# A change to a kernel

A Trainium2 kernel in Tile. Each change is traced through the code before it is run; then its result is given, and at the end why.

## The inputs

From the reference program:

~~~python
D_MODEL = 1024
BATCH = 1
SEQ = 1024
DEPTH = 2
N_META = 16
BLOCK_Q = 128
N_A_LAYERS = DEPTH // 2
N_B_LAYERS = DEPTH - N_A_LAYERS
SB_HEADS = 16
SB_HEAD_DIM = D_MODEL // SB_HEADS
DIFF_HEADS = 8
DIFF_QK_DIM = D_MODEL // DIFF_HEADS // 2
DIFF_V_DIM = 2 * DIFF_QK_DIM
ROPE_DIM = DIFF_QK_DIM // 4
ROPE_THETA = 500000.0
D_FF = 4 * D_MODEL
EPS = 1e-6
kernel_name = "yoco_stickbreak_diffattn_hybrid"
_drawn_inputs = setup_inputs
def setup_inputs(seed: int = 0) -> dict:
    key = jax.random.key(seed)
    ks = jax.random.split(key, 20)
    nrm = jax.random.normal
    f32 = jnp.float32
    def w(k, shape, fan_in):
        return nrm(k, shape, f32) * fan_in ** -0.5
    def gain(k, shape):
        return 1.0 + 0.05 * nrm(k, shape, f32)
    return {
        "x": nrm(ks[0], (BATCH, SEQ, D_MODEL), f32),
        "meta_tokens": nrm(ks[1], (N_META, D_MODEL), f32),
        "a_norm_g": gain(ks[2], (N_A_LAYERS, D_MODEL)),
        "a_w_qkv": w(ks[3], (N_A_LAYERS, D_MODEL, 3 * D_MODEL), D_MODEL),
        "a_w_o": w(ks[4], (N_A_LAYERS, D_MODEL, D_MODEL), D_MODEL),
        "kv_norm_g": gain(ks[5], (D_MODEL,)),
        "kv_w": w(ks[6], (D_MODEL, DIFF_HEADS * (2 * DIFF_QK_DIM + DIFF_V_DIM)), D_MODEL),
        "kv_k_norm_g": gain(ks[7], (2, DIFF_QK_DIM)),
        "b_norm_g": gain(ks[8], (N_B_LAYERS, D_MODEL)),
        "b_w_q": w(ks[9], (N_B_LAYERS, D_MODEL, DIFF_HEADS * 2 * DIFF_QK_DIM), D_MODEL),
        "b_q_norm_g": gain(ks[10], (N_B_LAYERS, 2, DIFF_QK_DIM)),
        "b_lambda": 0.1 * nrm(ks[11], (N_B_LAYERS, 4, DIFF_QK_DIM), f32),
        "b_subln_g": gain(ks[12], (N_B_LAYERS, DIFF_V_DIM)),
        "b_w_o": w(ks[13], (N_B_LAYERS, DIFF_HEADS * DIFF_V_DIM, D_MODEL), DIFF_HEADS * DIFF_V_DIM),
        "mlp_norm_g": gain(ks[14], (DEPTH, D_MODEL)),
        "mlp_w_in": w(ks[15], (DEPTH, D_MODEL, D_FF), D_MODEL),
        "mlp_w_out": w(ks[16], (DEPTH, D_FF, D_MODEL), D_FF),
    }
def setup_inputs(seed=0):
    import zlib
    import numpy as np
    out = dict(_drawn_inputs(seed))
    spreads = {}
    factors = {'kv_k_norm_g': 5.485, 'b_norm_g': 6.253, 'b_q_norm_g': 4.932, 'b_subln_g': 3.261}
    for name, (base, spread) in spreads.items():
        noise = np.random.default_rng([zlib.crc32(name.encode()), seed]).standard_normal(out[name].shape)
        drawn = base * np.exp(spread * noise) if base else spread * noise
        out[name] = __import__('jax').numpy.asarray(drawn.astype(out[name].dtype))
    for name, factor in factors.items():
        out[name] = (out[name] * factor).astype(out[name].dtype)
    return out
~~~

## The kernel

This version passes the check below. Parts that the changes do not touch are left out, as marked.

~~~python
import math
from contextlib import ExitStack
import concourse.bass as bass
import concourse.tile as tile
from concourse import mybir
from concourse._compat import with_exitstack
F32 = mybir.dt.float32
F32R = mybir.dt.float32r
BF16 = mybir.dt.bfloat16
AF = mybir.ActivationFunctionType
ALU = mybir.AluOpType
AX = mybir.AxisListType
PSUM = bass.MemoryType.PSUM
DRAM = bass.MemoryType.DRAM
P = 128
NM = 16
SEQ = 1024
T = NM + SEQ
D = 1024
KT = D // P
FF = 4 * D
# ... lines 22 to 25 left out
EPS = 1e-6
# ... lines 27 to 29 left out
NMF = 3
# ... lines 31 to 69 left out
def kernel_body(ctx: ExitStack, tc: tile.TileContext, inp, out):
# ... lines 71 to 73 left out
    def pool(name, bufs=1, stack=ctx, **kw):
# ... lines 75 to 105 left out
    def evac(o, i, ps=True, scale=None):
# ... lines 107 to 110 left out
        elif scale is None:
# ... lines 112 to 115 left out
    def scopy(o, i):
# ... lines 117 to 122 left out
        elif e == "v":
# ... lines 124 to 132 left out
    def mm(o, l, r, start, stop, **kw):
        return nc.tensor.matmul(o, lhsT=l, rhs=r, start=start, stop=stop, **kw)
    def tr(o, i, ident):
        return nc.tensor.transpose(out=o, in_=i, identity=ident)
    def pin(ins):
        tc.keep_in_program_order(ins)
    const = pool("const")
    dr = pool("dr", space=DRAM)
    cst = const.tile([P, C_D1], F32, name="cst")
    nc.sync.dma_start(out=cst, in_=inp["cst"][:, :C_D1])
    idf = cst[:, C_ID:C_ID + P]
    idr = const.tile([P, P], F32R, name="idr")
    nc.vector.tensor_copy(out=idr, in_=idf)
    idb = const.tile([P, 3, P], BF16, name="idb")
    nc.vector.tensor_copy(out=idb[:, 0, :], in_=idf)
    ones = const.tile([P, P], F32, name="ones")
    nc.gpsimd.memset(ones, 1.0)
    epst = const.tile([P, 1], F32, name="epst")
    nc.gpsimd.memset(epst, EPS)
    gains = const.tile([P, 48], F32, name="gains")
# ... lines 153 to 157 left out
    y_d = dr.tile([SEQ, D], F32, name="y_d")
    gqk = const.tile([P, 4, HD], F32, name="gqk")
# ... lines 160 to 162 left out
    nlam = const.tile([P, 1], F32, name="nlam")
    rsx = const.tile([P, 9], F32, name="rsx")
    BL = ((1, 2, 3, 0), (4, 5, 6), (7, 8))
# ... lines 166 to 168 left out
    def rstd_from(acc, n, pp, tp, r, tag):
        ps = pp.tile([P, 512], F32, tag="mm", name=f"rs_{tag}")
        mm(ps[:, :n], ones, acc, True, True)
        act(r, ps[:, :n], AF.Sqrt, scale=1.0 / D, bias=epst)
# ... lines 173 to 187 left out
    def mm3(ps, wh, wl, xh, xl, first, last):
        mm(ps, wh, xh, first, False)
        mm(ps, wh, xl, False, False)
        mm(ps, wl, xh, False, last)
# ... lines 192 to 206 left out
    def spans(lo, n):
        return [(c, max(lo, c0) - c0, min(lo + n, c0 + m) - max(lo, c0)) for c, (c0, m) in enumerate(CH)
# ... lines 209 to 217 left out
    def scores(pp, qa, qb, kk, n, msk, tag, wide):
        for c0, np_, w in score_pieces(n, wide):
            ps = pp.tile([P, 2 if wide else 1, 512], F32, tag="sc", name=f"sc_{tag}_{c0}")
            for j in range(np_):
# ... lines 222 to 224 left out
                mm(ps[:, j, :wp], qa, kk[:, s:s + wp], True, False, skip_group_check=True)
                mm(ps[:, j, :wp], qb, kk[:, s:s + wp], False, not diag, skip_group_check=True)
                if diag:
                    mm(ps[:, j, w - P:w], idb[:, 0, :], idb[:, msk, :], False, True, skip_group_check=True)
# ... lines 229 to 255 left out
    def put_o(sp, o, k, g, O):
        if O:
            done = 0
            for c, a, n in spans(NM + 256 * g, 256):
                src, s = o[:, done:done + n], slice(a, a + n)
# ... lines 261 to 294 left out
    with ExitStack() as st:
# ... lines 296 to 306 left out
        def proj_items(p):
# ... lines 308 to 316 left out
            def make(part):
                w = wts[part] = {}
                def load_w():
                    if p == 0 and first_w:
                        ws = first_w.pop(0)
                    else:
                        ws = pw.tile([P, KT, P], F32, tag="ws", bufs=2, name=f"ws{p}_{part}")
                        nc.sync.dma_start(out=ws, in_=wsrc[:, part * D + p * P:part * D + (p + 1) * P].rearrange("(k q) n -> q k n", q=P))
# ... lines 325 to 329 left out
                def item(c):
# ... lines 331 to 344 left out
                    if part < 2:
                        for h in range(2):
                            r = slice(h * HD, (h + 1) * HD)
# ... lines 348 to 362 left out
            def v_item():
                hi, lo, c, c0, n = later.pop(0)
# ... lines 365 to 394 left out
        def unit(p, h, g):
# ... lines 396 to 401 left out
            for bi in range(2):
                i = 2 * g + 1 + bi
                n = NM + P * i
                q = slice(bi * P, (bi + 1) * P)
# ... lines 406 to 415 left out
        def unit_av(p, h, g, w, fill):
# ... lines 417 to 421 left out
            def product(j, hi, lo):
                vs = d["v"][:, j, h].rearrange("q l e -> q (l e)")
                mm(acc, vs, hi, j == 1, False)
                mm(acc, vs, lo, False, False)
            weigh(sp, ps_tr, w, g, tag, zm, product, lambda z: mm(acc, d["vm"][:, h, :], z, False, True), fill)
# ... lines 427 to 433 left out
        def meta_scores(p, h):
            d = pair[p]
            ps = ps_av.tile([P, 256], F32, tag="av", name=f"zq{p}_{h}")
            mm(ps[:NM, :], d["qm", h], d["k2", h][:, 0:256], True, False)
            qb = swapped(d["qm", h], NM, "qbm", f"{p}_{h}")
            mm(ps[:NM, :], qb, d["k2", h][:, 0:256], False, True)
            nc.vector.tensor_scalar(out=zq[:, 2 * p + h, :], in0=ps[:NM, 0:NM], scalar1=rsa[0:NM, 0, 0:1], scalar2=None, op0=ALU.mult)
        def meta_queries():
# ... lines 442 to 460 left out
            for gr in range(2):
# ... lines 462 to 469 left out
                for l in range(2):
                    mm(ps[:, :P], vb, wb[:, l].rearrange("p h q -> p (h q)"), l == 0, l == 1)
# ... lines 472 to 481 left out
        CHV = [(c, 0, n) for c, (_, n) in enumerate(CH)]
# ... lines 483 to 498 left out
        def pump(t, need=()):
            while stream and (stream[0][0] < t or not done.issuperset(need)):
                _, q, i = stream.pop(0)
                if q is None:
                    i()
                    continue
# ... lines 505 to 532 left out
        def tokens(b):
# ... lines 534 to 536 left out
            xt = xbuf[-1][:n, b % 2, :D]
            nc.sync.dma_start(out=xt, in_=x_in[(b - 1) * P:b * P, :] if b else inp["meta_tokens"])
            if b in WLD:
                part = (1, 0, 2)[len(first_w)]
                first_w.append(pw.tile([P, KT, P], F32, tag="ws", bufs=2, name=f"ws0_{b}"))
                nc.sync.dma_start(out=first_w[-1], in_=wsrc[:, part * D:part * D + P].rearrange("(k q) n -> q k n", q=P))
            sq = sp.tile([P, T], F32, tag="kp", bufs=2, name=f"sq{b}")
            act(sq[:n, :D], xt, AF.Square, accum_out=rsa[:n, 0, b:b + 1])
            return xt
        def put_x(b, xt):
            n = P if b else NM
            t0 = NM + P * (b - 1) if b else 0
            c, off = [(c, t0 - c0) for c, (c0, m) in enumerate(CH) if c0 <= t0 < c0 + m][0]
# ... lines 550 to 557 left out
        def rms(c):
            b0, b1 = min(BL[c]), max(BL[c]) + 1
            r = rsa[:, 0, b0:b1]
            act(r, r, AF.Sqrt, scale=1.0 / D, bias=epst)
            nc.vector.reciprocal(out=r, in_=r)
            for i, v in ((1, 0.125), (2, -0.125)):
                nc.vector.tensor_scalar(out=rsa[:, i, b0:b1], in0=r, scalar1=v, scalar2=None, op0=ALU.mult)
            ps = ps_tr.tile([P, 512], F32, tag="tr", name=f"rb{c}")
            o = 0
            for b in range(b0, b1):
# ... lines 568 to 574 left out
        tc.keep_in_program_order(nc.scalar.preload_act_table_set("sqrt_and_others"))
# ... lines 576 to 595 left out
        for u, (p, h, g) in enumerate(units):
# ... lines 597 to 603 left out
            unit_av(p, h, g, ws_.pop(u), lambda x: pump(t - dt + dt * x))
            if p == 7 and not h and g == 0:
                meta_queries()
                WO = wo_part(NMF)
                fills = fill_items(KFA, O, CHV, lambda nm: sp.tile([P, 400], F32R, tag="phi", bufs=3, name=nm), ps_pj, WO, "a")
                stream += [(7 + FA0 + i * (FA1 - FA0) / len(fills), None, fi) for i, fi in enumerate(fills)]
# ... lines 610 to 615 left out
    def mlp_stage(li, WO, wo_src, wo_scale, O, views, kf, gcol, base, close_w, chunk_done, epilogue, bank_done):
# ... lines 617 to 631 left out
        def ps2(nm):
            return pp.tile([P, 2, 512], F32, tag="mm", name=nm)
        def ps1(nm):
            return ps2(nm)[:, 0]
        def wop(nm):
            return late["w"].tile([P, 2, 520], F32R, tag="wop", bufs=8, name=nm)
        def xblk(nm):
            return wop_.tile([P, 2, 4, nn], F32R, tag="wo", bufs=5, name=nm)
# ... lines 640 to 648 left out
        def step(m, v, k0):
            c, off, n = v
            t0 = CH[c][0] + off
            ps = ps1(f"op{tag}_{c}_{m}")
# ... lines 653 to 670 left out
        def rms_of(v):
            c, off, n = v
            ps = ps1(f"rs{tag}{c}")
            r = tp.tile([P, 4], F32, tag="r", bufs=3, name=f"r{tag}{c}")
            nf, rem = divmod(n, P)
            for i in range(nf + (rem > 0)):
                w = P if i < nf else rem
                ins = mm(ps[:w, 2 * i:2 * i + 2], accs[c][:, P * i:P * i + w], ones[:, 0:2], i == 0, i == nf + (rem > 0) - 1,
                         skip_group_check=True)
                if i == 0:
                    pin(ins)
            for w, i, k in [(P, 0, nf)] + ([(rem, nf, 1)] if rem else []):
                act(r[:w, i:i + k], ps[:w, 2 * i:2 * (i + k):2], AF.Sqrt, scale=1.0 / D, bias=epst[:w])
                nc.vector.reciprocal(out=r[:w, i:i + k], in_=r[:w, i:i + k])
            return r
        def normed(v, r):
            c, off, n = v
            ps = ps1(f"rb{tag}{c}")
# ... lines 689 to 697 left out
        def wo_load(m):
# ... lines 699 to 701 left out
            wo = xblk(f"wo{tag}_{m}").rearrange("p a b n -> p (a b n)")[:, :2048].rearrange("p (a k n) -> p a k n", a=2, n=P)
# ... lines 703 to 713 left out
        X7 = [{}, {}]
        def put(c, i, src):
            d = X7[c][i]
# ... lines 717 to 728 left out
        for v in views:
            load_hs(v, 0, NMF)
        for m in range(NMF, KT):
            if m == NMF + 2:
                load_hs(order[0], NMF, KT)
            wo_load(m)
        for v in order[1:]:
            load_hs(v, NMF, KT)
        for m in range(NMF):
# ... lines 738 to 744 left out
        def w_load(u):
            r = []
            for kh in range(2):
                t = raw(f"mws{tag}_{u}_{kh}")
                nc.sync.dma_start(out=t, in_=w_in[512 * kh:512 * kh + 512, 256 * u:256 * u + 256].rearrange("(k q) n -> q k n", q=P))
                r += [t[:, :, :P], t[:, :, P:]]
            raws[u] = r
        def w_split(u, i):
            a11, a21, a12, a22 = raws[u]
            s = {1: a11, 5: a21, 2: a12, 4: a22}.get(i)
            if i == 5:
                tt(a21, a21, a22, ALU.add)
            elif s is None:
                s = srow(f"s{i}{tag}_{u}")[:, :512].rearrange("p (k n) -> p k n", n=P)
                if i == 6:
                    sums[u] = s
                    tt(s, a21, a11, ALU.subtract)
                else:
                    tt(s, a22 if i == 7 else a12, sums[u], ALU.subtract)
            w = wop(f"w{i}{tag}_{u}")
            h, l = (w[:, x, :512].rearrange("p (k n) -> p k n", n=P) for x in range(2))
            acopy(h, s)
            tt(l, s, f(h), ALU.subtract)
            wops[u, i] = h, l
        def unit(u, parts, more):
            if u + 2 < NPAIR:
                w_load(u + 2)
            mc = late["mc"]
            U = {i: mc.tile([P, half], F32, tag="u", bufs=10, name=f"u{i}{tag}_{u}") for i in (1, 3, 5, 2, 4, 6, 7)}
            y12 = mc.tile([P, half], F32, tag="u", bufs=10, name=f"y{tag}_{u}")
            for pi, cs in enumerate(parts):
                last_part = pi == len(parts) - 1
                q1, q2, q3 = (ps2(f"mi{tag}_{u}_{pi}_{x}") for x in range(3))
                b1, b2, b3 = (q[:, cs[0]:cs[-1] + 1, :nn] for q in (q1, q2, q3))
                def s(t):
                    return t[:, cs[0] * nn:cs[-1] * nn + nn].rearrange("p (c n) -> p c n", n=nn)
                def relu2(o, x):
                    act(o, x, AF.Relu)
                    act(o, o, AF.Square)
                done = set()
                for pn, i in enumerate(PROD1):
                    q = {1: q1, 6: q1, 7: q1, 4: q1, 5: q2, 3: q3, 2: q3}[i]
                    h, l = wops[u, i]
                    for k in range(4):
                        for wi, (w, y) in enumerate(((h, 0), (h, 1), (l, 0))):
                            for c in cs:
                                ins = mm(q[:, c, :nn], w[:, k], X7[c][i][:, y, k], k == 0 and wi == 0 and i in (1, 5, 2, 3),
                                         k == 3 and wi == 2, skip_group_check=True)
                                if k == 0 and wi == 0 and c == cs[0]:
                                    pin(ins)
                    new = done | {i}
                    def now(*need):
                        return i in need and new >= set(need)
                    if i in (1, 6, 7):
                        acopy(s({1: U[1], 6: y12, 7: U[3]}[i]), b1)
                    if now(1, 2):
                        tt(s(U[1]), b3, s(U[1]), ALU.add)
                        relu2(s(U[1]), s(U[1]))
                    if now(6, 5):
                        tt(s(y12), b2, s(y12), ALU.add)
                    if now(7, 5):
                        tt(s(U[3]), b2, s(U[3]), ALU.add)
                        relu2(s(U[3]), s(U[3]))
                    if now(6, 5, 3):
                        tt(s(y12), b3, s(y12), ALU.add)
                        relu2(s(y12), s(y12))
                        tt(s(U[5]), s(y12), s(U[1]), ALU.subtract)
                    if now(6, 5, 3, 7):
                        tt(s(U[7]), s(U[3]), s(y12), ALU.subtract)
                        tt(s(U[6]), s(U[3]), s(U[5]), ALU.subtract)
                    if i == 4:
                        relu2(s(U[2]), b1)
                        tt(s(U[4]), s(U[2]), s(U[6]), ALU.subtract)
                    done = new
                    if last_part and u + 1 < NPAIR:
                        w_split(u + 1, PROD1[pn])
                    more(pi, pn)
            for i in (1, 3, 5, 7, 6, 2, 4):
                nc.sync.dma_start(out=u_d[:, u, i - 1, :half], in_=U[i])
        todo = []
        def work(n):
# ... lines 826 to 852 stand in the diff
        def second(pi, pn):
# ... lines 854 to 870 stand in the diff
            unit(u, ((0, 1),), lambda *a: None)
        st_x.close()
        st_wo.close()
        st_h, st_q = ExitStack(), ExitStack()
        hq = pool(f"hq{tag}", stack=st_h)
        rq = pool(f"rq{tag}", stack=st_q, side="right")
        wr = w_out.rearrange("(f a q) n -> a q f n", a=2, q=P)
        r11 = rq.tile([P, NPAIR, 512], F32, name=f"r11{tag}")
        ra = [act_pool.tile([P, n, 512], F32, tag=f"act{c}", name=f"ra{c}{tag}") for c, n in ((0, 12), (1, 12), (2, 8))]
        H = hq.tile([P, 8, D] if li else [P, KT, tok], F32, name=f"hq{tag}")
        def res(k, f0, n=1):
            return ra[2][:, 4 * k + f0 - 12:4 * k + f0 - 12 + n] if f0 >= 12 else ra[1 - k][:, f0:f0 + n]
        def load_q(mh, nh):
            for h in range(2):
                if li:
                    o = 512 * h + 256 * nh
                    pin(nc.sync.dma_start(out=H[:, 4 * h + 2 * nh:4 * h + 2 * nh + 2, 512 * mh:512 * mh + 512],
                                          in_=y_d[o:o + 256, 512 * mh:512 * mh + 512].rearrange("(b q) n -> q b n", q=P)))
                else:
                    s = slice(half * h + nn * nh, half * h + nn * nh + nn)
                    pin(nc.sync.dma_start(out=H[:, 4 * mh:4 * mh + 4, s], in_=h_d[:, 4 * mh:4 * mh + 4, s]))
        def load_w(k, f0):
            t, c0 = (r11[:, f0:f0 + 4], 0) if k < 0 else (res(k, f0, 4), 512)
            pin(nc.sync.dma_start(out=t, in_=wr[max(k, 0), :, f0:f0 + 4, c0:c0 + 512]))
        loads = {2: {4: [lambda: load_w(-1, 0)], 6: [lambda: load_w(-1, 4)], 8: [lambda: load_q(0, 0)],
                     10: [lambda: load_w(-1, 8)], 12: [lambda: load_w(-1, 12)], 14: [lambda: load_w(0, 0), lambda: load_w(1, 0)]},
                 1: {2: [lambda: load_w(0, 4), lambda: load_w(1, 4)], 6: [lambda: load_w(0, 8), lambda: load_w(1, 8)],
                     9: [lambda: load_q(0, 1)], 11: [lambda: load_w(0, 12), lambda: load_w(1, 12)]},
                 6: {4: [lambda: load_q(1, 1)], 8: [lambda: load_q(1, 0)]}}
        def half_add(mh, nh, x):
            if li:
                hv = H[:, 4 * (x // 2) + 2 * nh + x % 2, 512 * mh:512 * mh + 512]
            else:
                m, h = divmod(x, 2)
                hv = H[:, 4 * mh + m, half * h + nn * nh:half * h + nn * nh + nn]
            tt(hv, hv, pss[x], ALU.add)
        def operands(i, fi):
            a11, a21, a22 = r11[:, fi], res(0, fi)[:, 0], res(1, fi)[:, 0]
            bs = srow(f"b{tag}_{i}_{fi}")[:, :half]
            nc.sync.dma_start(out=bs, in_=u_d[:, fi, i - 1, :half])
            if i in (2, 3):
                if fi % 2 == 0:
                    late["a12"] = raw(f"a12{tag}_{i}_{fi}").rearrange("p a b -> p (a b)").rearrange("p (f n) -> p f n", n=512)
                    nc.sync.dma_start(out=late["a12"], in_=wr[1, :, fi:fi + 2, :512])
                a = late["a12"][:, fi % 2]
                if i == 3:
                    tt(a, a, a11, ALU.subtract)
            elif i == 7:
                a = srow(f"a{tag}_{i}_{fi}")[:, :512]
                tt(a, a22, a11, ALU.subtract)
            else:
                if i == 6:
                    tt(a21, a21, a22, ALU.add)
                    tt(a11, a21, a11, ALU.subtract)
                a = {1: a11, 6: a11, 4: a22, 5: a21}[i]
            w, b = wop(f"wa{tag}_{i}_{fi}"), wop(f"wb{tag}_{i}_{fi}")
            for t, s, n in ((w, a, 512), (b, bs, half)):
                acopy(t[:, 0, :n], s)
                tt(t[:, 1, :n], s, f(t[:, 0, :n]), ALU.subtract)
            return w, b
        def products(i, fi, x, w, b):
            first, last = fi == 0 and i in (2, 1, 5), fi == NPAIR - 1
            for wi, (p, q) in enumerate(((0, 0), (0, 1), (1, 0))):
                if li:
                    l, r = b[:, p, x * P:x * P + P], w[:, q, :512]
                else:
                    m, h = divmod(x, 2)
                    l, r = w[:, p, m * P:m * P + P], b[:, q, h * nn:h * nn + nn]
                mm(pss[x], l, r, first and wi == 0, last and wi == 2, skip_group_check=True)
        nb = 4 if li else 8
        for i in PROD2:
            if i in (2, 1, 5):
                qs = [ps2(f"mo{tag}_{i}_{x}") for x in range(nb // 2)]
                pss = [q[:, x, :512 if li else nn] for q in qs for x in range(2)]
            mh, nh = {2: (0, 0), 1: (0, 0), 6: (0, 1), 7: (1, 1), 4: (1, 0), 5: (1, 1), 3: (0, 1)}[i]
            held = 4 if i == PROD2[-1] else 0
            for fi in range(NPAIR - held):
                for fn in loads.get(i, {}).get(fi, ()):
                    fn()
                w, b = operands(i, fi)
                for x in range(nb):
                    products(i, fi, x, w, b)
                work(3)
            if held:
                work(len(todo))
                ops = [(fi, *operands(i, fi)) for fi in range(NPAIR - held, NPAIR)]
            for x in range(nb):
                if held:
                    for fi, w, b in ops:
                        products(i, fi, x, w, b)
                half_add(mh, nh, x)
                if held:
                    bank_done(x, mh, nh, H, mw)
            if i in (1, 4, 5, 3):
                todo = epilogue(i, mh, nh, H, mw, hq, ps1)
                if i == 3:
                    work(len(todo))
        st_q.close()
        st_w.close()
        st_h.close()
# ... lines 971 to 994 stand in the diff
    def row_a(H, mw, m, c, a, n):
        t0 = CH[c][0] + a
        hv = H[:, m, t0:t0 + n]
        acopy(XB[c][:, 0, m, a:a + n], hv)
        tt(XB[c][:, 1, m, a:a + n], hv, f(XB[c][:, 0, m, a:a + n]), ALU.subtract)
        acc = acc_["x"][:, t0:t0 + n]
        if t0 not in accd:
            act(acc, hv, AF.Square)
            accd.add(t0)
        else:
            sq = mw.tile([P, 520], F32, tag="s", bufs=5, name=f"sqx{t0}_{m}")[:, :n]
            act(sq, hv, AF.Square)
            tt(acc, acc, sq, ALU.add)
    def epilogue_a(i, mh, nh, H, mw, hq, ps1):
# ... lines 1009 to 1015 stand in the diff
        for c in range(3):
            XB.append(act_tile(c, "xb"))
        out_ = []
        for mh, nh in ((0, 0), (1, 0), (1, 1)):
            for h in range(2):
                t0 = 520 * h + 260 * nh
                for m in range(4 * mh, 4 * mh + 4):
                    out_ += [lambda m=m, s=s: row_a(H, mw, m, *s) for s in spans(t0, 260)]
                out_.append(lambda mh=mh, t0=t0: store(mh, t0))
        return out_
    def bank_done_a(x, mh, nh, H, mw):
        m, h = divmod(x, 2)
        for s in spans(520 * h + 260 * nh, 260):
            row_a(H, mw, 4 * mh + m, *s)
    mlp_stage(0, WO, inp["a_w_o"][0], None, O, CHV, KFA, G_M0, 0, stw.close, lambda *a: None, epilogue_a, bank_done_a)
    rebalance(EBB)
    BCH = [(0, NM, 384), (1, 0, 384), (2, 0, 256)]
    stw = stack()
    pw = pool("wb", stack=stw, side="right")
    with ExitStack() as st:
        sp = pool("sb", stack=st)
        ps_sc = pool("bsc", bufs=3, stack=st, space=PSUM)
        ps_tr = pool("btr", bufs=2, stack=st, space=PSUM)
        ps_av = pool("bav", bufs=1, stack=st, space=PSUM)
        ps_pj = pool("bpj", bufs=2, stack=st, space=PSUM)
        lpt = sp.tile([P, 4, HD], F32, tag="kn", bufs=2, name="lpt")
        nc.sync.dma_start(out=lpt, in_=inp["b_lambda"][0].partition_broadcast(P))
        lpr = sp.tile([P, 2, HD], F32, tag="kn", bufs=2, name="lpr")
        lsum = sp.tile([P, 2], F32, name="lsum")
        lv = lpt.rearrange("p (a b) d -> p a b d", b=2)
        tt(lpr, lv[:, :, 0, :], lv[:, :, 1, :], ALU.mult)
        nc.vector.tensor_reduce(out=lsum, in_=lpr, axis=AX.X, op=ALU.add)
        act(lsum, lsum, AF.Exp)
        tt(nlam, lsum[:, 1:2], lsum[:, 0:1], ALU.subtract)
        nc.vector.tensor_scalar(out=nlam, in0=nlam, scalar1=-LAM_INIT, scalar2=None, op0=ALU.add)
        zmeta = [sp.tile([P, 256], F32R, name=f"bzm{i}") for i in range(1)]
        vmeta = [sp.tile([P, 2, P], F32R, name=f"bvm{i}") for i in range(2)]
        xm = sp.tile([P, KT, 48], F32R, name="xm")
        for z in zmeta + vmeta + [xm]:
            nc.gpsimd.memset(f(z), 0.0)
        acopy(xm[:, :, 0:NM], f(XB[0][:, 0, :, 0:NM]))
        acopy(xm[:, :, 32:48], f(XB[0][:, 1, :, 0:NM]))
        wq, wkv = inp["b_w_q"][0], inp["kv_w"]
        heads = {}
        def rsqrt(v, n, tag, tg="n"):
            y = sp.tile([P, 8], F32, tag=f"{tg}y", bufs=2, name=f"ny{tag}")[:, :n]
            a = sp.tile([P, 8], F32, tag=f"{tg}a", bufs=2, name=f"na{tag}")[:, :n]
            act(y, v, AF.Ln)
            newton(y, v, a)
            return y
        def rope_block(h, b, ps, tm):
            tag = f"{h}_{b}"
            n = 6 if b == 1 else 4
            ss = sp.tile([P, 8], F32, tag="ss", bufs=2, name=f"ss{tag}")
            sq = sp.tile([P, 4, HD], F32, tag="sq", bufs=1, name=f"bsq{tag}")
            kn = sp.tile([P, 6, HD], F32, tag="kn", bufs=2, name=f"kn{tag}")
            raw = sp.tile([P, 4, HD], F32, tag="raw", bufs=2, name=f"raw{tag}")
            evac(raw.rearrange("p m d -> p (m d)"), ps[:, 0:2 * P], scale=rsx[:, b:b + 1])
            act(sq, raw, AF.Square)
            load["v"] += 60 + 1.04 * 4 * HD
            nc.vector.tensor_reduce(out=ss[:, 0:4], in_=sq, axis=AX.X, op=ALU.add)
            if b == 1:
                nc.vector.memset(ss[:, 4:6], 1.0)
                nc.gpsimd.memset(kn[:, 4:6], 1.0)
                for m in range(2):
                    act(sq[:NM, m], tm[:, m * HD:(m + 1) * HD], AF.Square, accum_out=ss[:NM, 4 + m:5 + m])
            nc.vector.tensor_scalar(out=ss[:, :n], in0=ss[:, :n], scalar1=1.0 / HD, scalar2=EPS, op0=ALU.mult, op1=ALU.add)
            y = rsqrt(ss[:, :n], n, tag)
            tt(kn[:, 0:4], raw, y[:, 0:4, None].to_broadcast([P, 4, HD]), ALU.mult)
            if b == 1:
                tt(kn[:NM, 4:6], tm[:, 0:P].rearrange("p (m d) -> p m d", d=HD), y[:NM, 4:6, None].to_broadcast([NM, 2, HD]), ALU.mult)
                ptt(kn[:, 4:6], kn[:, 4:6], gqk[:, 2:4], ALU.mult)
            ptt(kn[:, 0:4], kn[:, 0:4], gqk, ALU.mult)
            t0 = 0 if b == 1 else b
            cs = []
            for o in (C_COS, C_SIN):
                tab = cst[:, o:o + 80].rearrange("p (s e) -> p s e", e=8)
                cs.append(tab[:, t0:t0 + 1].to_broadcast([P, 4, 8]))
            x1, x2 = kn[:, 0:n, 0:8], kn[:, 0:n, 8:16]
            r = [sp.tile([P, 6, 8], F32, tag="rp", bufs=4, name=f"rp{i}_{tag}") for i in range(4)]
# ... lines 1096 to 1119 left out
        def b_items(h):
# ... lines 1121 to 1127 left out
            def load_w():
                for k in range(KT):
                    ws = pw.tile([P, 3 * P], F32, tag="ws", bufs=3, name=f"bws{h}_{k}")
                    for j, (src, col) in enumerate(((wq, h * P), (wkv, h * P), (wkv, D + h * P))):
# ... lines 1132 to 1134 left out
                    for s, gc in ((slice(0, P), G_Q), (slice(P, 3 * P), G_KV)):
# ... lines 1136 to 1142 left out
            def item(b):
# ... lines 1144 to 1146 left out
                if b == 0:
                    for k in range(KT):
                        wh, wl = W[k]
                        mm(ps[:48, P:], xm[:, k, :], wh[:, P:], k == 0, False)
                        mm(ps[:48, P:], xm[:, k, :], wl[:, P:], False, k == KT - 1)
# ... lines 1152 to 1154 left out
                    nc.vector.tensor_scalar(out=tm, in0=tm, scalar1=rsx[0:NM, 0:1], scalar2=None, op0=ALU.mult)
# ... lines 1156 to 1165 left out
                r = rsx[:, b:b + 1]
# ... lines 1167 to 1170 left out
        def b_unit(h, g):
# ... lines 1172 to 1179 left out
            for bi in range(2):
                i = 2 * g + 1 + bi
                n = NM + P * i
                q = slice(bi * P, (bi + 1) * P)
                e = []
                sm = sp.tile([P, 2, 8], F32, tag="mx", bufs=4, name=f"mx{tag}_{bi}")
                for m in range(2):
# ... lines 1187 to 1189 left out
                    for j, (ps, _, pw) in enumerate(pcs):
# ... lines 1191 to 1197 left out
                    for j, (ps, k0, pw) in enumerate(pcs):
# ... lines 1199 to 1213 left out
        def b_unit_av(h, g, w, fill):
# ... lines 1215 to 1218 left out
            def product(j, hi, lo):
                vh, vl = d["v"][:, j, 0, :], d["v"][:, j, 1, :]
                mm(acc, vh, hi, j == 1, False)
                mm(acc, vh, lo, False, False)
                mm(acc, vl, hi, False, False)
            def product_meta(z):
                mm(acc, d["vm"][:, 0, :], z, False, False)
                mm(acc, d["vm"][:, 1, :], z, False, True)
# ... lines 1227 to 1233 left out
        def head_sum(h, g):
# ... lines 1235 to 1238 left out
            for bi in range(2):
                mm(psq[:, 2 * bi:2 * bi + 2], d["sq"][g][:, bi * P:(bi + 1) * P], ones[:, 0:2], bi == 0, bi == 1, skip_group_check=True)
            vcopy(d["ss"][:, 2 * g:2 * g + 2], psq[:, 0:4:2], True)
        def head_norm(h, g0, g1):
            d = heads[h]
            q = slice(2 * g0, 2 * g1)
            ss, s0 = d["ss"][:, q], d["s0"][:, q]
            e = sp.tile([P, 8], F32, tag="oa", bufs=2, name=f"oe{h}_{g0}")[:, q]
            stt(e, s0, EPS, s0, ALU.mult, ALU.mult)
# ... lines 1248 to 1268 left out
        def pump(t, need=()):
            while stream and (stream[0][0] < t or any(n in stream for n in need)):
                n = stream.pop(0)
                _, h, late, b = n
                if h is None:
                    b()
                    continue
# ... lines 1276 to 1312 left out
        for u, (h, g) in enumerate(units):
# ... lines 1314 to 1317 left out
            b_unit_av(h, g, ws_.pop(u), lambda x: pump(h + frac[g] + (frac[g + 1] - frac[g]) * x))
            if h == HB - 1 and len(O) == 3 and WO is None:
# ... lines 1320 to 1322 left out
                stream += [(h + FB0 + i * (FB1 - FB0) / len(fills), None, 1, fi) for i, fi in enumerate(fills)]
# ... lines 1324 to 1327 left out
            elif h and not g:
# ... lines 1329 to 1334 left out
            if last and g in (1, 2):
                head_norm(h, g - 1, g)
                pend.append(g - 1)
                while len(O) == 3 and pend:
                    head_out(h, pend.pop(0), O)
# ... lines 1340 to 1349 left out
    def to_rows(hs, v, ps1, srow):
        c, off, n = v
        t0 = CH[c][0] + off - NM
        for b in range(t0 // P, (t0 + n) // P):
            for k4 in range(2):
                ps = ps1(f"ty{b}_{k4}")
# ... lines 1356 to 1363 left out
    def epilogue_b(i, mh, nh, H, mw, hq, ps1):
# ... lines 1365 to 1370 left out
_OUTS = [((1, SEQ, D), "float32")]
# ... lines 1372 to 1390 left out
~~~

## The check

Each version is built for the chip and then run in the instruction-level simulator with its race detector on. The run must end, and the outputs must be finite and agree with the reference within bounds. A version can fail by a data race, a semaphore race, a deadlock, NaN or inf, wrong values, a read of memory that it has not written, or a refusal by the build. The simulator fills memory that was never written with NaN and refuses most reads of bytes that still belong to an earlier tile. Tile gives a tile its slot at its first write; tiles of one tag take their slots in the order in which the code first writes them, while other ready work may be reordered; a deadlock over slots is found when the kernel is built.

## Change 1, to the kernel above

~~~diff
--- before.py
+++ after.py
@@ -826,27 +826,26 @@
             for _ in range(min(n, len(todo))):
                 todo.pop(0)()
         w_load(0)
-        w_load(1)
         splits = list(PROD1)
         for ci, v in enumerate(order):
             for m in range(NMF, KT):
                 step(m, v, 0)
-                if ci and m == NMF + 1:
+                if ci and m == NMF + 2 - ci:
                     chunk_done(hs, order[ci - 1], ps1, srow)
                     r = rms_of(order[ci - 1])
-                if ci and m == NMF + 2:
+                if ci and m == NMF + 3 - ci:
                     normed(order[ci - 1], r)
                     if ci == 2:
                         xa, xb = xact(1, 3, f"xa{tag}"), xact(2, 2, f"xb{tag}")
                         X7[1] = {1: xa[:, 0], 5: xa[:, 1], 2: xa[:, 2], 3: xb[:, 0], 6: xb[:, 1]}
+                        X7[1] |= {i: xblk(f"x{i}{tag}") for i in (7, 4)}
                         todo = ops7(1)
-                if ci == 1:
-                    for i in splits[:2 if m > NMF + 2 else 1]:
-                        w_split(0, splits.pop(0))
-                if ci == 2 and m > NMF + 1:
-                    work(2)
-        X7[1] |= {i: xblk(f"x{i}{tag}") for i in (7, 4)}
+                if ci and splits:
+                    w_split(0, splits.pop(0))
+                if ci == 2 and m > NMF:
+                    work(3)
         work(99)
+        w_load(1)
         st_h1.close()
         late["mc"] = pool(f"mc{tag}", stack=st_x, side="right")
         chunk_done(hs, order[2], ps1, srow)
@@ -854,17 +853,17 @@
             nonlocal todo
             if pi:
                 return
-            if pn == 1:
+            if pn == 2:
                 late["r"] = rms_of(order[2])
-            elif pn == 2:
+            elif pn == 3:
                 normed(order[2], late["r"])
                 st_tp.close()
                 xc = xact(0, 3, f"xc{tag}")
                 X7[0] = {1: xc[:, 0], 5: xc[:, 1], 2: xc[:, 2]} | {i: xblk(f"y{i}{tag}") for i in (3, 6, 7)}
                 X7[0][4] = pool(f"fb{tag}", stack=st_x, side="right").tile([P, 2, 4, nn], F32R, name=f"xd{tag}")
                 todo = ops7(0)
-            elif pn > 2:
-                work(3)
+            elif pn > 3:
+                work(4)
         unit(0, ((1,), (0,)), second)
         st_h0.close()
         for u in range(1, NPAIR):
@@ -971,24 +970,18 @@
         st_all.close()
     XB, accd, pend = [], set(), []
     acc_ = {}
-    def norms(ps1, c):
-        blocks = [(b, max(0, NM + P * (b - 1))) for b in BL[c]]
-        rs = ps1(f"rsx{c}")
-        for i, (b, o) in enumerate(blocks):
-            w = P if b else NM
-            mm(rs[:w, 2 * i:2 * i + 2], acc_["x"][:, o:o + w], ones[:, 0:2], i == 0, i == len(blocks) - 1, skip_group_check=True)
-        if c == 0:
-            tc.keep_in_program_order(nc.scalar.preload_act_table_set("natural_log_exp_and_others"))
-        full = [b for b in BL[c] if b]
-        b0 = full[0]
-        for p, q, i, k in ((P, slice(b0, b0 + len(full)), 0, len(full)), (NM, slice(0, 1), len(full), 1)):
-            if p == NM and c:
-                continue
-            v, y, t = (const.tile([P, 4], F32, tag="nx", bufs=6, name=f"nx{c}_{p}_{j}")[:p, :k] for j in range(3))
-            nc.vector.tensor_scalar(out=v, in0=rs[:p, 2 * i:2 * (i + k):2], scalar1=1.0 / D, scalar2=EPS,
+    def norms(ps1):
+        rs = ps1("rsx")
+        for b in (1, 2, 3, 4, 5, 6, 7, 8, 0):
+            w, o = (P, NM + P * (b - 1)) if b else (NM, 0)
+            mm(rs[:w, 2 * b:2 * b + 2], acc_["x"][:, o:o + w], ones[:, 0:2], b == 1, b == 0, skip_group_check=True)
+        tc.keep_in_program_order(nc.scalar.preload_act_table_set("natural_log_exp_and_others"))
+        for p, q in ((P, slice(1, 9)), (NM, slice(0, 1))):
+            v, y, t = (const.tile([P, 8], F32, tag="nx", bufs=6, name=f"nx{p}_{j}")[:p, :q.stop - q.start] for j in range(3))
+            nc.vector.tensor_scalar(out=v, in0=rs[:p, 2 * q.start:2 * q.stop:2], scalar1=1.0 / D, scalar2=EPS,
                                     op0=ALU.mult, op1=ALU.add)
             ln = nc.scalar.activation(out=y, in_=v, func=AF.Ln)
-            if c == 0 and p == P:
+            if p == P:
                 tc.keep_in_program_order(ln)
             newton(y, v, t)
             nc.vector.tensor_copy(out=rsx[:p, q], in_=y)
@@ -1009,7 +1002,7 @@
         def store(mh, t0):
             nc.sync.dma_start(out=h_d[:, 4 * mh:4 * mh + 4, t0:t0 + 260], in_=H[:, 4 * mh:4 * mh + 4, t0:t0 + 260])
         if i == 3:
-            return [lambda c=c: norms(ps1, c) for c in range(3)] + [lambda h=h: store(0, 520 * h + 260) for h in range(2)]
+            return [lambda: norms(ps1)] + [lambda h=h: store(0, 520 * h + 260) for h in range(2)]
         if i != 5:
             return []
         acc_["x"] = hq.tile([P, T], F32, name="accx")
~~~

### Trace

1. The diff, in order.
 - `w_load(1)` moves from before the `order` loop to after `work(99)`. It touches the `raw` tiles `mws*_1_*` and the sync queue.
 - `chunk_done`/`rms_of` go from `m == NMF + 1` to `NMF + 2 - ci`, and `normed` from `NMF + 2` to `NMF + 3 - ci`. These touch `ps1` (tag "mm"), `r`, `hs`, act1 and act2.
 - `X7[1] |= {... (7, 4)}` moves up to `normed`. It touches tag "wo", bufs=5.
 - The splits of pair 0 become one per `m` for `ci` 1 and 2. They touch "wop", `srow` and `raws[0]`.
 - `work(2)` from m 5 becomes `work(3)` from m 4.
 - `second` moves by one `pn`, with `work(4)` in place of `work(3)`.
 - `norms` makes one PSUM tile instead of three, with "nx" tiles 8 wide. The todo list of `epilogue_a` gets one `norms` entry.

2. Split count. NMF=3 and KT=8, so m runs 3..7. Old code: one each at m=3,4,5 and two each at m=6,7 in `ci == 1`, 7 in all. New code: five in `ci == 1`, then m=3 and m=4 of `ci == 2`, again 7. `if ci and splits` stops at the empty list. All seven "wop" pairs (bufs=8) are produced before `unit(0, ...)`.

3. `sums[0]` now lives across other work. Which splits read it? `tt(s, a22 if i == 7 else a12, sums[u], ...)` serves 7 and 3. The order of `PROD1` is left out, but the code constrains it: 5 rewrites `a21` before 6 reads it; 7 and 3 read what 6 made; `U[5]` at `now(6, 5, 3)` needs `U[1]`, so 2 precedes 3; `i == 4` reads `U[6]`, so 4 follows 7 and 3. Hence 4 is seventh and the sixth is 3 or 7. The sixth runs at `ci == 2`, m=3, after `chunk_done(hs, order[1], ps1, srow)`. In stage B that may call `to_rows`, with four or six (block, k4) trips that may take `srow` tiles.

4. Can that be a deadlock over `srow`? The s6 tile holds one slot until the sixth split reads it. The other rows are short-lived. Tile takes a slot from the free pool, so a held tile occupies one slot and the rest recycle through the others; a cycle needs all slots held by tiles whose last readers come later in code. Across `chunk_done` the printed lines show only `sums[0]` held that way, since other split rows are read by their own `acopy` and `tt`. The definition of `srow` and the body of `to_rows` are left out. No cycle follows from the printed lines, but this is the least certain place.

5. "wo" slots. `wo_load(m)` makes five tiles for m=3..7, filling bufs=5. Now x7 and x4 are requested at `ci == 2`, m=4. Does either wait on a later reader? `step(4, v, 0)` runs before `normed` in that trip. With `order[2]` the last view, wo_3 and wo_4 have had their last step. Two slots are freed and two are needed; wo_5 to wo_7 stay. The y tiles 3, 6 and 7 come in `second`, after steps 5, 6 and 7. The first writes come from `work(3)`, later in the code than `normed`. No tile waits on code behind it.

6. act1 and act2. `xact(1, 3)` and `xact(2, 2)` overlay slots that the attention outputs of chunks 1 and 2 plausibly used. `X7[0]` uses `xact(0, 3)` only after the last chunk, which points to chunk 0 being `order[2]`. The others' steps end with `ci == 1`, before `normed` of `order[1]` at `ci == 2`. The old code made these tiles with chunk 0's steps still running too; the new point is one trip earlier and needs no further step of chunk 1 or 2.

7. Data for the early `normed`. At `ci == 1`, `chunk_done` and `rms_of` fall at m=4 and `normed` at m=5, unchanged. At `ci == 2`, `rms_of` is at m=3 and `normed` at m=4. `order[1]` finished step 7 in the preceding trip of the outer loop, so `accs` and `hs` are complete. `r` is assigned at m=3 and read at m=4. It is the right variable, since the `ci == 1` value was consumed at m=5 of that trip.

8. `todo`. It is set at m=4, and `work(3)` follows in the same trip and at m=5,6,7; `work(99)` empties it. The names 7 and 4 now exist before any `ops7(1)` item runs, so no `KeyError` is possible there. In `second`, the old code called `work(3)` at pn 3,4,5,6, up to twelve items; the new calls `work(4)` at pn 4,5,6, also up to twelve. So `X7[0]` is filled to the same count before part 1 reads it. `normed` at pn 3 follows `rms_of` at pn 2, and `st_tp.close()` follows the last printed `tp` user. `q1`..`q3` still share tag "mm" with one extra tile at a time.

9. `w_load(1)`. Its first reader is `w_split(1, ...)` in the last part of `unit(0)`, after the load. `unit(0)` itself issues `w_load(2)` afterwards, so the tag order is still 0, 1, 2. Nothing printed reads `raws[1]` sooner.

10. `norms` matmuls. Columns `2 * b:2 * b + 2` run from 0 to 18, inside one bank. b=1 starts with w=128, so `first_mm` covers all four quadrants; the Trainium skill (PSUM) states that it clears bits of the whole 2 KiB bank there. The other blocks find clear bits in their own columns and overwrite. b=0 writes 16 partitions of columns 0:2. Accumulation cannot reach another block's columns.

11. Could another block be issued before the unpinned b=1? Block 1 covers tokens 16..143, inside the nh=0 span 0..259 whose row sums are all in the earlier todo. Blocks 2, 3, 4, 7 and 8 and part of 6 need nh=1 tokens, finished in `bank_done_a`. Block 5 (528..655) and block 0 are ready early too, but the rs tile needs a "mm" slot: `pss` holds the four pair tiles until `half_add` frees one. By then block 1 is ready as well and stands earlier in the code. TensorE completes matmuls in issue order. The reversal has no driver.

12. `norms` reads. For P, `rs[:128, 2:18:2]` gives 8 values, matching `y` and `rsx[:, 1:9]`. For NM, `rs[:16, 0:2:2]` gives 1, matching `rsx[:16, 0:1]`. The later reader of column 0 is `rsx[0:NM, 0:1]`, so partitions 16 and up are not read there. The "nx" tag has six tiles and six are made; growth is at most 96 bytes. VectorE reading fp32 PSUM with one tensor input is legal. The `Ln` for P is pinned after the table preload, and the NM `Ln` comes later on the same engine. The list item `lambda: norms(ps1)` matches the new signature.

13. Weighing. The counts, slot lifetimes and bank flags close. What remains is step 4, `sums[0]` held over `chunk_done` on a small row tag, closed by slots coming from a free pool. The riskiest new access is the early write of x7 and x4, closed by `step(m, v, 0)` preceding it at m=3 and m=4. The forecast is that the version passes, with a slot deadlock as the main alternative.

Verdict before the run: it passes the check (chance of passing: 75 in 100).

### Result

The version passed the check. It also gave the right result on a Trainium2 chip.

## Why change 1 passed

A near version read memory that it had not written, or went out of bounds:

~~~text
RuntimeError: Attempt to read data for psum tensor rsx_17094 (id: 801) accessed memory that's potentially conflicting with
  - moa_5_0_15780 (line 633, id: 797)
~~~

From that version to this one:

~~~diff
--- before.py
+++ after.py
@@ -973,7 +973,7 @@
     def norms(ps1):
         rs = ps1("rsx")
-        for b in range(9):
+        for b in (1, 2, 3, 4, 5, 6, 7, 8, 0):
             w, o = (P, NM + P * (b - 1)) if b else (NM, 0)
-            mm(rs[:w, 2 * b:2 * b + 2], acc_["x"][:, o:o + w], ones[:, 0:2], b == 0, b == 8, skip_group_check=True)
+            mm(rs[:w, 2 * b:2 * b + 2], acc_["x"][:, o:o + w], ones[:, 0:2], b == 1, b == 0, skip_group_check=True)
         tc.keep_in_program_order(nc.scalar.preload_act_table_set("natural_log_exp_and_others"))
         for p, q in ((P, slice(1, 9)), (NM, slice(0, 1))):
~~~

The easiest place to break is the merged `norms`, where nine matmuls share one tile, `rs`, and only one carries the start flag. The printed line that keeps it right is `for b in (1, 2, 3, 4, 5, 6, 7, 8, 0):` with `b == 1` as start. Block 1 writes 128 partitions, so its start flag reaches all four quadrants; block 0, with `w` = 16, comes last.

The deciding rule is the Trainium skill's (PSUM): the start matmul clears written-bits over its whole 2 KiB bank, but only in the quadrants it writes.

The near version started at block 0. That start covers quadrant 0 alone. Block 1 then writes partitions 32 to 127 without a start, in a bank earlier used by the tile `moa_5_0`. The message names exactly that pair: a read for `rsx` conflicting with `moa_5_0`. Whether the refused read is the accumulating matmul's or VectorE's is not printed; likely the matmul's. On the chip, by the same page, those quadrants would likely add stale sums (not run for the near version).

The removed per-chunk code kept the same guard through `BL = ((1, 2, 3, 0), ...`. The moved split, load and `X7[1]` lines keep their order of producer before reader.

The trace in hindsight. The forecast was right. Step 10 decided it: "b=1 starts with w=128, so `first_mm` covers all four quadrants", which is the line the near version lacked. Recounting: seven splits, room for twelve `work` items, columns 0 to 18, at most 96 bytes of growth and six "nx" tiles all hold.

Step 4 rested on the left-out `srow` and `to_rows`; the pass settles that no slot deadlock arises there. Step 6 inferred the owners of the act slots, and step 5 relied on the unprinted slot use; both came through. Step 11's order argument, that block 1 is issued before the rest, also came through in the run. The final ranking put the risk on x7 and x4 rather than on the start flag, where the near version failed.

To carry over. When several PSUM groups are merged into one bank under a single start flag, check that the first matmul writes every quadrant that the later ones write; a 16-partition block must not be the one that starts when a later block writes other quadrants.
